# A change to a kernel

A Trainium2 kernel in raw Bass. Each change is traced through the code before it is run; then its result is given, and at the end why.

## The inputs

From the reference program:

~~~python
D_MODEL = 1024
BATCH = 1
SEQ = 512
DEPTH = 2
D_FF = 2816
MLSTM_HEADS = 4
MLSTM_HEAD_DIM = 64
MLSTM_WIDTH = MLSTM_HEADS * MLSTM_HEAD_DIM
MLSTM_CHUNK = 64
SSM_HEADS = 8
SSM_HEAD_DIM = 64
SSM_WIDTH = SSM_HEADS * SSM_HEAD_DIM
SSM_STATE = 128
SSM_GROUPS = 2
SSM_CONV = 4
SSM_CONV_DIM = SSM_WIDTH + 2 * SSM_GROUPS * SSM_STATE
SSM_CHUNK = 128
DIFF_HEADS = 4
DIFF_QK_DIM = 32
DIFF_V_DIM = 64
DIFF_WIDTH = DIFF_HEADS * DIFF_V_DIM
Q_BLOCK = 128
REL_BUCKETS = 32
REL_MAX_DIST = 128
D_MIX = MLSTM_WIDTH + SSM_WIDTH + DIFF_WIDTH
IN_SPLIT_SIZES = (MLSTM_WIDTH, MLSTM_WIDTH, MLSTM_WIDTH, MLSTM_WIDTH, MLSTM_HEADS, MLSTM_HEADS,
                  SSM_WIDTH, SSM_CONV_DIM, SSM_HEADS,
                  2 * DIFF_HEADS * DIFF_QK_DIM, 2 * DIFF_HEADS * DIFF_QK_DIM, DIFF_WIDTH)
D_IN = sum(IN_SPLIT_SIZES)
NORM_EPS = 1e-6
DEPTH_2 = 1
BRANCH_WIDTH = D_MODEL
N_BRANCH = 3
EPS = 1e-6
NEG_INF = -1e30
FORCED = 1e4
LRU_WIDTH = BRANCH_WIDTH
LRU_BLOCKS = 8
def setup_inputs(seed=0):
    out = dict(first_inputs(seed))
    for name, value in second_inputs(seed + 1).items():
        if name != "x":
            out[name + "_2"] = value
    return out
def setup_inputs(seed=0):
    import zlib
    import numpy as np
    out = dict(_drawn_inputs(seed))
    spreads = {}
    factors = {'ssm_conv_b': 3.278,
     'conv_b_2': 3.318,
     'lru_b_gates_2': 64.0,
     'cmp_pos_2': 3.754,
     'gla_norm_2': 3.555,
     'rel_table_2': 3.475}
    for name, (base, spread) in spreads.items():
        noise = np.random.default_rng([zlib.crc32(name.encode()), seed]).standard_normal(out[name].shape)
        drawn = base * np.exp(spread * noise) if base else spread * noise
        out[name] = __import__('jax').numpy.asarray(drawn.astype(out[name].dtype))
    for name, factor in factors.items():
        out[name] = (out[name] * factor).astype(out[name].dtype)
    return out
~~~

## The kernel

This version passes the check below. Parts that the changes do not touch are left out, as marked.

~~~python
from contextlib import ExitStack, contextmanager
import numpy as np
import concourse.bass as bass
from concourse import mybir
F32 = mybir.dt.float32
F32R = mybir.dt.float32r
ACT = mybir.ActivationFunctionType
ALU = mybir.AluOpType
AX = mybir.AxisListType.X
P = 128
SEQ = 512
TT = SEQ // P
# ... lines 13 to 23 left out
class Arena:
    def __init__(self, nc, at, end):
        self.nc, self.at, self.end = nc, at, end
# ... lines 27 to 31 left out
    def fits(self, shape):
        return self.at + self.size(shape) <= self.end
    def sb(self, name, shape, dtype=F32):
        size = self.size(shape)
        assert self.at + size <= self.end, (name, self.at + size - self.end)
        t = self.nc.alloc_sbuf_tensor_at(f"{name}_{self.nc.next_id()}", shape, dtype, offset=self.at)
        self.at += size
        return t
    @contextmanager
    def scope(self):
        at = self.at
        yield self
        self.at = at
# ... lines 45 to 59 left out
        self.sem = ctx.enter_context(nc.semaphore(name))
        self.n = 0
    def at(self, n):
        return self.sem, self.n + n
# ... lines 64 to 66 left out
class Weights:
# ... lines 68 to 113 left out
    def high_to(self, act, t):
        while self.n_high <= min(t, len(self.tiles) - 1):
# ... lines 116 to 120 left out
            act.activation(self.hi[:, s, :, :], self.raw[:, s, :, :], ACT.Copy).then_inc(self.halved[s], 1)
            self.n_high += 1
    def low_to(self, pool, t):
        while self.n_low <= min(t, len(self.tiles) - 1):
            i = self.n_low
            s, n = i % SLOTS, i // SLOTS
            pool.wait_ge(self.halved[s], n + 1)
            pool.tensor_tensor(self.lo[:, s, :, :], self.raw[:, s, :, :], self.hi[:, s, :, :].bitcast(F32), ALU.subtract)\
                .then_inc(self.split[s], 1)
            self.n_low += 1
# ... lines 131 to 157 left out
FIRST_SEMS = {"bias_turned": 1, "logged": 1, "b_ready": 1, "b_moved": 1, "acs_ready": 1, "rowed": 1, "cols_turned": 1, "cols_kept": 1, "floored": 1,
# ... lines 159 to 166 left out
    def __init__(self, a):
        self.bias, self.a_log = a.sb("g_bias", [72, 1]), a.sb("a_log", [72, 1])
        self.m_gain, self.s_gain = a.sb("m_gain", [P, 2]), a.sb("s_gain", [P, 4])
        self.conv_w, self.conv_b = a.sb("conv_w", [P, 8, 4]), a.sb("conv_b", [P, 8])
        self.d_skip = a.sb("d_skip", [P, S_HEADS])
        self.q_gain, self.k_gain = a.sb("q_gain", [P, 1]), a.sb("k_gain", [P, 1])
        self.lam4, self.sub_gain = a.sb("lam4", [P, 4, DF_QK]), a.sb("sub_gain", [P, 1])
        self.lam = a.sb("lam", [P, 2])
class Shared:
    def __init__(self, nc, ctx):
        base = (nc.sbuf_base + 31) // 32 * 32
        end = nc.sbuf_usable_end // 32 * 32
        ctx.enter_context(nc.sbuf_tensor("all", [P, (end - base) // 4 - 8], F32))
        a = Arena(nc, base, end)
        self.nc = nc
        self.on = On(nc)
        self.ps = ctx.enter_context(nc.psum_tensor("ps", [P, 8, BANK], F32))
        self.x_T = a.sb("x_T", [P, KD, SEQ])
        self.rstd = a.sb("rstd", [P, SEQ])
        self.rcol = a.sb("rcol", [P, TT])
        self.gains = a.sb("gains", [P, 3 * LAYERS + 4, KD])
        self.ident = a.sb("ident", [P, P])
# ... lines 189 to 195 stand in the diff
        self.one = a.sb("one", [P, 1])
        self.lam_init = a.sb("lam_init", [P, LAYERS])
        self.params = [Params(a) for _ in range(LAYERS)]
        self.lru_params = LruParams(a)
        self.low = a.at
        self.h_hi = a.sb("h_hi", [P, KD, SEQ], F32R)
        self.h_lo = a.sb("h_lo", [P, KD, SEQ], F32R)
        self.ring = a.at
        self.w = Weights(nc, ctx, a)
        self.work = a.at
        self.end = end - 32
        self.arena = a
        a.end = self.end
        self.over_h = nc.alloc_sbuf_tensor_at("over_h", [P, KD, SEQ], F32, offset=self.low)
        self.sems = self.w.loaded + self.w.halved + self.w.split + self.w.used
        def count(name):
            n = Count(nc, ctx, name)
            self.sems.append(n.sem)
            return n
        self.gain_loaded, self.merged_done, self.first_loaded = (
            count(n) for n in ("gain_loaded", "merged_done", "first_loaded"))
        names = dict.fromkeys(name for sems in (FIRST_SEMS, LRU_SEMS, FRONT_SEMS, NSA_SEMS, GLA_SEMS) for name in sems)
        self.mixer = {name: count("mixer_" + name) for name in names}
        self.lru_loaded = count("lru_loaded")
        self.gains_loaded, self.ident_ready, self.x_loaded, self.rows_written = (
            count(n) for n in ("gains_loaded", "ident_ready", "x_loaded", "rows_written"))
        self.tab_cleared, self.tab_loaded, self.rows_laid = count("tab_cleared"), count("tab_loaded"), count("rows_laid")
        self.closed, self.x_done, self.squared, self.added, self.h_high, self.h_low = (
            count(n) for n in ("closed", "x_done", "squared", "added", "h_high", "h_low"))
        self.summed, self.rooted, self.inverted, self.rcol_turned, self.rcol_ready = (
            count(n) for n in ("summed", "rooted", "inverted", "rcol_turned", "rcol_ready"))
        self.gate_out, self.up_out, self.opened, self.product, self.a_high, self.a_low = (
            count(n) for n in ("gate_out", "up_out", "opened", "product", "a_high", "a_low"))
        self.gates_stored = [count(f"gates_stored{i}") for i in range(2)]
        self.chunk_out, self.token_out = (count(n) for n in ("chunk_out", "token_out"))
# ... lines 231 to 236 stand in the diff
        pool.memset(c.ones[:, :], 1.0)
        pool.memset(c.eps[:, :], EPS)
        pool.memset(c.one[:, :], 1.0)
        for p in c.params:
            pool.memset(p.bias[:, :], 0.0)
            pool.memset(p.a_log[:, :], 0.0)
        pool.drain()
        pool.affine_select(out=c.ident[:, :], in_=c.ident[:, :], compare_op=ALU.not_equal, fill=1.0,
                           base=0, pattern=[[-1, P]], channel_multiplier=1)
        pool.drain().then_inc(c.ident_ready.sem, 1)
        for l in range(LAYERS):
# ... lines 248 to 254 stand in the diff
        pool.affine_select(out=c.bound[:, :], in_=c.bound[:, :], compare_op=ALU.is_ge, fill=MASKED,
# ... lines 256 to 271 stand in the diff
        pool.drain()
def norm_scratch(c):
    a = c.arena
    return a.sb("sq", [P, 2, SEQ]), a.sb("acc", [P, SEQ])
def squares_and_highs(c, act, g, scratch, summed_by_pe=False):
    sq, acc = scratch
    xb, ab = c.x_done.n, c.added.n
    for m in range(KD):
        act.wait_ge(c.x_done.sem, xb + m + 1)
        if m >= 3:
            act.wait_ge(c.added.sem, ab + m - 2 + summed_by_pe)
        act.activation(acc[:, :] if m == 0 else sq[:, m % 2, :], c.x_T[:, m, :], ACT.Square).then_inc(c.squared.sem, 1)
        act.activation(c.h_hi[:, m, :], c.x_T[:, m, :], ACT.Copy, scale=c.gains[:, g, m:m + 1]).then_inc(c.h_high.sem, 1)
def sum_squares(c, pool, scratch):
    sq, acc = scratch
    qb = c.squared.n
    for m in range(1, KD):
        pool.wait_ge(c.squared.sem, qb + m + 1)
        if m > 1:
            pool.drain()
        pool.tensor_tensor(acc[:, :], acc[:, :], sq[:, m % 2, :], ALU.add).then_inc(c.added.sem, 1)
def h_rest(c, dve, g, m):
    dve.wait_ge(c.h_high.sem, c.h_high.n + m + 1)
    dve.scalar_tensor_tensor(out=c.h_lo[:, m, :], in0=c.x_T[:, m, :], scalar=c.gains[:, g, m:m + 1],
                             in1=c.h_hi[:, m, :].bitcast(F32), op0=ALU.mult, op1=ALU.subtract).then_inc(c.h_low.sem, 1)
# ... lines 297 to 302 left out
def finish_norm(c, acc, want_columns):
# ... lines 304 to 311 left out
    def root_on(act):
        act.wait_ge(c.summed.sem, c.summed.n + 1)
        act.activation(c.rstd[:, :], c.ps[:, 7, :], ACT.Sqrt, scale=1.0 / D, bias=c.eps[:, :]).then_inc(c.rooted.sem, 1)
    def columns_on(act):
        act.wait_ge(c.rcol_turned.sem, c.rcol_turned.n + 1)
        act.activation(c.rcol[:, :], c.ps[:, 7, 0:TT], ACT.Copy).then_inc(c.rcol_ready.sem, 1)
# ... lines 318 to 330 left out
def load_x(nc, c, x, g):
    a = c.arena
    with a.scope():
# ... lines 334 to 355 left out
        def _(pool):
            c.w.low_to(pool, 0)
# ... lines 358 to 409 left out
def rows_into_x(c, t0, n, hi, lo, ready, order, free, scale, g, scratch):
# ... lines 411 to 422 left out
    def _(pool):
        w.low_to(pool, t0 + n + 1)
        sum_squares(c, pool, scratch)
    @c.on.vector
    def _(dve):
        dve.wait_ge(c.gains_loaded.sem, c.gains_loaded.n)
        for m in range(KD):
            bank_closed(c, dve, t0 + n - 1, m)
            dve.scalar_tensor_tensor(out=c.x_T[:, m, :], in0=c.ps[:, m, :], scalar=scale, in1=c.x_T[:, m, :],
# ... lines 432 to 448 left out
def ffn(nc, c, acc, scale, g, finish=None, square_on=None):
    w = c.w
    a = c.arena
    t0 = w.take(3 * KF)
    with a.scope():
        a_hi, a_lo = a.sb("a_hi", [P, KF, SEQ], F32R), a.sb("a_lo", [P, KF, SEQ], F32R)
        both = a.sb("both", [P, 4, SEQ])
        gt, up = both[:, 0:2, :], both[:, 2:4, :]
        sum_on, turn_on, root_on, columns_on, invert_on, done = finish_norm(c, acc, False)
        gb, ub, ob, pb, hb, lb = (x.n for x in (c.gate_out, c.up_out, c.opened, c.product, c.a_high, c.a_low))
# ... lines 459 to 462 left out
        def _(pool):
            w.low_to(pool, t0 + 2 * KF + 2)
# ... lines 465 to 477 left out
        def _(act):
            def high(i):
                act.wait_ge(c.product.sem, pb + i + 1)
                act.activation(a_hi[:, i, :], up[:, i % 2, :], ACT.Copy).then_inc(c.a_high.sem, 1)
# ... lines 482 to 492 left out
        def _(dve):
# ... lines 494 to 497 left out
            def low(i):
                dve.wait_ge(c.a_high.sem, hb + i + 1)
                dve.tensor_tensor(a_lo[:, i, :], up[:, i % 2, :], a_hi[:, i, :].bitcast(F32), ALU.subtract)\
# ... lines 501 to 518 left out
        def ready(pe, j):
            pe.wait_ge(c.a_low.sem, lb + j + 1)
# ... lines 521 to 527 left out
        if finish is None:
            rows_into_x(c, *args, scale, g, scratch)
# ... lines 530 to 532 left out
def split_source(c, src, hi, lo):
    sb = c.s_high.n
    @c.on.scalar
    def _(act):
        for k in range(KD):
            act.activation(hi[:, k, :], src[:, k, :], ACT.Copy).then_inc(c.s_high.sem, 1)
    @c.on.vector
    def _(dve):
        for k in range(KD):
            dve.wait_ge(c.s_high.sem, sb + k + 1)
            dve.tensor_tensor(lo[:, k, :], src[:, k, :], hi[:, k, :].bitcast(F32), ALU.subtract).then_inc(c.s_low.sem, 1)
    c.s_high.n += KD
    c.s_low.n += KD
# ... lines 546 to 557 left out
def post_norm(nc, c, args, scratch, mixed, g_post, g=None):
    t0, n, hi, lo, ready, order, free = args
# ... lines 560 to 570 left out
    def _(act):
# ... lines 572 to 574 left out
        for m in range(KD):
            bank_closed(c, act, t0 + n - 1, m)
            act.activation(mixed[:, m, :], c.ps[:, m, :], ACT.Copy, scale=c.gains[:, g_post, m:m + 1])
            if m >= 3:
                act.wait_ge(c.added.sem, ab + m - 2)
            act.activation(acc[:, :] if m == 0 else sq[:, m % 2, :], c.ps[:, m, :], ACT.Square, scale=D ** -0.5)\
                .then_inc(c.squared.sem, 1)
    @c.on.gpsimd
    def _(pool):
        w.low_to(pool, t0 + n + 1)
# ... lines 585 to 640 left out
def store_x(nc, c, out):
    with c.arena.scope() as a:
        xo = a.sb("xo", [P, KD, TT, P])
        xb, tb, kb, sb = (n.n for n in (c.x_done, c.turned, c.kept, c.stored))
# ... lines 645 to 652 left out
        def _(act):
            for k in range(KD):
                act.wait_ge(c.turned.sem, tb + k + 1)
                act.activation(xo[:, k, :, :].rearrange("p t n -> p (t n)"), c.ps[:, k, :], ACT.Copy).then_inc(c.kept.sem, 1)
# ... lines 657 to 676 left out
class BiasRows:
    def __init__(self, nc, c, tables, scratch, scratch_win):
        self.c = c
        a = Arena(nc, c.end - 4 * (32 + BACK + SEQ), c.end)
        self.high = max(32 * i + heads for i, (table, heads) in enumerate(tables))
        self.tab, self.f = a.sb("tab", [self.high, 32]), a.sb("f", [self.high, BACK + SEQ])
        self.parts, at = [], 0
# ... lines 684 to 709 left out
    def write_to(self, sp):
        sp.wait_ge(self.c.rows_laid.sem, 1)
        for table, of, at in self.parts:
            sp.dma_start(self.scratch[at, :], self.f[of, :]).then_inc(self.c.rows_written.sem, 16)
        of = self.parts[1][1]
        end = BACK + WINDOW
        sp.dma_start(self.scratch_win[:, 0:end], self.f[of, 0:end]).then_inc(self.c.rows_written.sem, 16)
        sp.dma_start(self.scratch_win[:, end:end + BACK], self.f[of, 0:BACK]).then_inc(self.c.rows_written.sem, 16)
# ... lines 718 to 720 left out
BACK = P
WINDOW = 256
# ... lines 723 to 768 left out
class FirstMixer:
    def __init__(self, nc, at, end):
        def sb(name, shape, offset, dtype=F32):
            return nc.alloc_sbuf_tensor_at(f"{name}_{nc.next_id()}", shape, dtype, offset=at + offset)
        self.x72, self.cum = sb("x72", [72, SEQ], 0), sb("cum", [72, SEQ], 2048)
# ... lines 774 to 777 left out
        self.a8, self.nbias = small.sb("a8", [72, 1]), small.sb("nbias", [72, 1])
# ... lines 779 to 784 left out
        self.s_sum = small.sb("s_sum", [P, 2, TT])
        self.d_sum, self.m_sum = small.sb("d_sum", [P, 16]), small.sb("m_sum", [P, 16])
        self.d_floor, self.m_floor = small.sb("d_floor", [P, 16]), small.sb("m_floor", [P, 16])
        self.xr = sb("xr", [P, 2, SEQ], 12288)
        self.xs = sb("xs", [P, 4, SEQ], 16384)
        self.dv = sb("dv", [P, TT, 2 * P], 12288)
        self.dqk = sb("dqk", [P, TT, SEQ], 16384)
        self.o, self.mo = sb("o", [P, TT, 2 * P], 16384), sb("mo", [P, TT, 2 * P], 20480)
        self.bc = sb("bc", [P, 4, SEQ], 24576)
        self.mqk = sb("mqk", [P, 4, SEQ], 24576)
        self.xdt = sb("xdt", [P, TT, SEQ], 32768)
        self.z = sb("z", [P, TT, SEQ], 32768)
        self.y = sb("y", [P, TT, SEQ], 40960)
        self.wgt = sb("wgt", [P, 2, TRI], 49152)
        self.mv = sb("mv", [P, TT, M_HEADS, 65], 59392)
        f = 59392 + 4160
        self.qk_T = sb("qk_T", [P, 4, SEQ], f)
        self.tiles = sb("tiles", [P, DF_HEADS, SEQ], f + 8192)
        self.turned = sb("turned", [P, DF_HEADS, SEQ], f + 16384)
        self.q_sq = sb("q_sq", [P, TT, SEQ], f + 16384)
        self.prob = sb("prob", [P, 3, 2, SEQ], f + 16384)
        self.prob_T = sb("prob_T", [P, 2, SEQ], f + 28672)
        self.y_hi, self.y_lo = sb("y_hi", [P, KD, SEQ], f, F32R), sb("y_lo", [P, KD, SEQ], f + 16384, F32R)
# ... lines 808 to 814 stand in the diff
    s = c.mixer
    t0 = w.take(N_TILES + KD)
    fb, kb = c.chunk_out.n, c.token_out.n
    sum_on, turn_on, root_on, columns_on, invert_on, done = finish_norm(c, acc, True)
    ps = c.ps
    ROW, OUT, TURN, D_OUT = 5, 6, 6, 7
    features = [d for d, tile in enumerate(TILES) if tile[0] in BY_FEATURE]
    pairs = [d for d, tile in enumerate(TILES) if tile[0] not in BY_FEATURE and tile[2] == 0]
    unit_at = {d: u for u, d in enumerate(UNIT_AT)}
    def key_of(u):
        return u // 4 if u < 8 else u - 6
    def diff_steps(d):
        return range(4 * (d - DIFF_AT), 4 * (d - DIFF_AT) + 4) if DIFF_AT <= d < DIFF_AT + 5 else ()
    def bank_free(d, bank):
        for e in range(d - 1, -1, -1):
            if e in pairs:
                return c.token_out.at(4 * pairs.index(e) + (2 if bank == 0 else 4))
            if e in features and e % 2 == bank:
                return c.chunk_out.at(features.index(e) + 1)
        return None
    def block(buf, j, t):
        return m.wgt[:, buf, TRI_AT[j] + (t - j) * P:TRI_AT[j] + (t - j + 1) * P]
    def scores_at(j):
        return ps[:, 2 + TRI_AT[j] // BANK, TRI_AT[j] % BANK:TRI_AT[j] % BANK + TRI_W[j]]
    def gain_of(k):
        return p.m_gain[:, k:k + 1] if k < 2 else p.s_gain[:, k - 2:k - 1] if k < 6 else p.lam[:, 1:2]
    @c.on.sync
    def _(sp):
        w.load_to(sp, t0 + 4)
        sp.wait_ge(*c.h_low.at(0))
        sp.wait_ge(*c.rows_written.at(0))
        for h in range(DF_HEADS):
            src = scratch[h, BACK - 127:BACK - 127 + SEQ]
# ... lines 848 to 855 stand in the diff
    def _(pe):
        def dense(d, q):
            kind, i, half = TILES[d]
            t = t0 + d
            if q == 0:
                w.ready(pe, t)
            if kind in BY_FEATURE:
                if q == 0 and d >= 2:
                    pe.wait_ge(*bank_free(d, d % 2))
                for k in (2 * q, 2 * q + 1):
                    if d == 0:
                        pe.wait_ge(*c.h_low.at(k + 1 - KD))
                    for n, (wt, low) in enumerate(w.passes(t, k)):
                        mm = pe.matmul(ps[:, d % 2, :], wt, (c.h_hi, c.h_lo)[low][:, k, :], start=(k == 0 and n == 0),
                                       stop=(k == KD - 1 and n == 2))
            else:
                if half == 0 and q % 2 == 0:
                    pe.wait_ge(*bank_free(d, q // 2))
                hi, lo = w.wide(w.hi, t), w.wide(w.lo, t)
                for k in range(4):
                    for n, (wt, low) in enumerate(((hi, 0), (hi, 1), (lo, 0))):
                        mm = pe.matmul(ps[:, q // 2, (q % 2) * 2 * P:(q % 2 + 1) * 2 * P],
                                       (c.h_hi, c.h_lo)[low][:, 4 * half + k, q * P:(q + 1) * P], wt[:, k, :],
# ... lines 879 to 882 left out
        def turn_gates():
            pe.wait_ge(*s["rowed"].at(1))
            pe.wait_ge(*s["acs_ready"].at(1))
            for t in range(TT):
                at = t * P
                for off, src in ((0, m.neg72), (4, m.x72), (8, m.s72)):
                    mm = pe.transpose(ps[:, ROW, 12 * t + off:12 * t + off + 4], src[0:4, at:at + P], c.ident[0:4, 0:4])
            for t in range(TT):
                at = t * P
                for off, src in ((0, m.x72), (8, m.s72)):
                    mm = pe.transpose(ps[:, 4, 16 * t + off:16 * t + off + 8], src[64:72, at:at + P], c.ident[64:72, 64:72])
            pe.drain().then_inc(s["cols_turned"].sem, 1)
        def turn_xs(t):
            if t == 0:
                pe.wait_ge(*s["silued"].at(4))
            if t == 1:
                pe.wait_ge(*c.rcol_ready.at(1))
            if t >= 2:
                pe.wait_ge(*s["xdt_ready"].at(t - 1))
            for k in range(4):
                mm = pe.transpose(ps[:, 6 + t % 2, k * P:(k + 1) * P], m.xs[:, k, t * P:(t + 1) * P], c.ident[:, :])
            mm.then_inc(s["xs_turned"].sem, 1)
        def row(u):
# ... lines 906 to 919 stand in the diff
            if kind == "ssm" and h % 4:
                return
            if u == 0:
                pe.wait_ge(*s["silued"].at(6))
            else:
                pe.wait_ge(*s["weighed"].at(u))
            if u == 4:
                pe.wait_ge(*s["silued"].at(8))
            if u == 8:
                pe.wait_ge(*c.chunk_out.at(features[-3] and len(features) - 2))
            if u == 10:
                pe.wait_ge(*c.chunk_out.at(len(features)))
            for j in range(TT):
                if kind == "ssm":
                    key, query = m.bc[:, h // 4, j * P:(j + 1) * P], m.bc[:, 2 + h // 4, j * P:]
                else:
                    b = 64 * (h % 2)
                    key, query = m.mqk[b:b + 64, 2 + h // 2, j * P:(j + 1) * P], m.mqk[b:b + 64, h // 2, j * P:]
                mm = pe.matmul(scores_at(j), key, query, start=True, stop=True)
            mm.then_inc(s["scored"].sem, 1)
        def out(u):
            kind, h = UNITS[u]
            pe.wait_ge(*s["weighed"].at(u + 1))
# ... lines 943 to 953 left out
        def turn_qk(k):
# ... lines 955 to 959 left out
            for t in range(TT):
                mm = pe.transpose(ps[:, ROW, t * P:(t + 1) * P], m.dqk[:, t, k * P:(k + 1) * P], c.ident[:, :])
# ... lines 962 to 1100 left out
    def _(act):
        def tokens(d):
# ... lines 1103 to 1106 left out
            for q in range(TT):
                src = ps[:, q // 2, (q % 2) * 2 * P:(q % 2 + 1) * 2 * P]
                func = ACT.Copy
# ... lines 1110 to 1119 left out
                act.activation(dst, src, func, scale=c.rcol[:, q:q + 1]).then_inc(c.token_out.sem, 1)
        def gates():
            act.wait_ge(*s["bias_turned"].at(1))
            act.wait_ge(*c.chunk_out.at(1))
            act.activation(m.l72[:, :], m.x72[:, :], ACT.Abs, bias=p.bias[:, :])
            act.activation(m.s72[:, :], m.x72[:, :], ACT.Relu, bias=p.bias[:, :])
            act.activation(m.a8[:, :], p.a_log[:, :], ACT.Exp)
            act.drain()
            act.activation(m.l72[:, :], m.l72[:, :], ACT.Exp, scale=-1.0)
            act.activation(m.s72[32:36, :], m.x72[32:36, :], ACT.Relu, bias=m.nbias[32:36, :], scale=-1.0)
            act.activation(m.a8[:, :], m.a8[:, :], ACT.Copy, scale=-1.0)
# ... lines 1131 to 1140 left out
        def d_exps(v):
# ... lines 1142 to 1144 left out
            for i in range(2):
                ins = act.activation(m.prob[:, v % 3, i, 0:n], m.prob[:, v % 3, i, 0:n], ACT.Exp, scale=-1.0,
                                     bias=m.nmax[:, v, i:i + 1], accum_out=m.d_total[:, v, i:i + 1])
            ins.then_inc(s["d_exped"].sem, 1)
        def d_lay(v):
# ... lines 1150 to 1154 left out
            act.activation(m.prob_T[:, v % 2, 0:n], ps[:, TURN, 0:n], ACT.Copy).then_inc(s["d_laid"].sem, 1)
        def d_take(half):
            act.wait_ge(*s["d_outed"].at(8 * half + 8))
            for e in range(2):
                h = 2 * half + e
                ins = act.activation(m.o[:, :, h * 64:(h + 1) * 64],
                                     ps[:, D_OUT, e * 256:(e + 1) * 256].rearrange("p (t d) -> p t d", d=64), ACT.Copy)
            ins.then_inc(s["d_taken"].sem, 1)
        def y_high(i):
            k = Y_ORDER[i]
            act.wait_ge(*s["y_turned"].at(i + 1))
            act.activation(m.y_hi[:, k, :], ps[:, Y_BANK[i], :], ACT.Copy, scale=gain_of(k)).then_inc(s["y_high"].sem, 1)
        def s_squares(g):
            act.wait_ge(*s["f_gated"].at(g + 1))
            if g:
                act.drain()
            for t in range(TT):
                act.activation(m.junk[:, t, :], m.y[:, t, g * 256:(g + 1) * 256], ACT.Square,
                               accum_out=m.s_sum[:, g, t:t + 1])
            act.drain()
            act.activation(m.s_sum[:, g, :], m.s_sum[:, g, :], ACT.Sqrt, scale=1.0 / 256, bias=c.eps[:, :])\
                .then_inc(s["f_rooted"].sem, 1)
        act.wait_ge(*c.first_loaded.at(0))
        for d in range(N_TILES + 1):
            w.high_to(act, t0 + d + 2)
            if d == 1:
                root_on(act)
                gates()
            if d >= 1 and TILES[d - 1][2] == 1:
                tokens(d - 1)
            if d == 3:
# ... lines 1186 to 1193 stand in the diff
                act.wait_ge(*s["dotted"].at(1))
                act.activation(m.dots[:, :], m.dots[:, :], ACT.Exp).then_inc(s["dot_exped"].sem, 1)
            if 2 <= d <= 9:
                silu(d - 2)
            if d == 15:
                act.wait_ge(*s["q_summed"].at(2))
                act.activation(m.q_norm[:, :], m.q_norm[:, :], ACT.Sqrt, scale=1.0 / DF_QK, bias=c.eps[:, :])\
                    .then_inc(s["q_rooted"].sem, 1)
            if d == 16:
                for k in range(4):
                    act.wait_ge(*s["q_turned"].at(k + 1))
                    act.activation(m.qk_T[:, k, :], ps[:, ROW, :], ACT.Copy, scale=(p.q_gain if k < 2 else p.k_gain)[:, 0:1])\
                        .then_inc(s["q_kept"].sem, 1)
            if d in unit_at:
                exps(unit_at[d])
            if d in (12, 13):
                i = d - 12
                act.wait_ge(*s["tiles_ready"].at(1))
                act.wait_ge(*c.token_out.at(4 * i + 4))
                act.activation(m.q_sq[:, :, i * 2 * P:(i + 1) * 2 * P], m.dqk[:, :, i * 2 * P:(i + 1) * 2 * P], ACT.Square)\
                    .then_inc(s["q_squared"].sem, 1)
            for k in diff_steps(d):
                if k < 16:
# ... lines 1217 to 1229 left out
            if d - 2 in unit_at and UNITS[unit_at[d - 2]][0] == "mlstm":
                u = unit_at[d - 2]
                act.wait_ge(*s["outed"].at(u + 1))
                act.activation(m.num[:, :, UNITS[u][1], :], ps[:, OUT + u % 2, 0:260].rearrange("p (t n) -> p t n", n=65),
                               ACT.Copy).then_inc(s["taken"].sem, 1)
# ... lines 1235 to 1254 left out
    def _(dve):
# ... lines 1256 to 1265 left out
        def evict(d):
            kind, i, half = TILES[d]
            w.wait_used(dve, t0 + d)
            if kind == "rows":
                ins = dve.tensor_tensor(m.x72[:, :], ps[0:72, d % 2, :], c.rstd[0:72, :], ALU.mult)
            else:
                dst = m.xr[:, (d - 1) % 2, :] if kind == "xbc" else m.mqk[:, i, :]
                ins = dve.tensor_tensor(dst, ps[:, d % 2, :], c.rstd[:, :], ALU.mult)
            ins.then_inc(c.chunk_out.sem, 1)
            if kind == "xbc":
                conv(d - 1)
        def gates_early():
            dve.wait_ge(*s["logged"].at(1))
            dve.tensor_tensor(m.s72[:, :], m.s72[:, :], m.l72[:, :], ALU.add)
            dve.drain()
            dve.tensor_tensor_scan(m.cum[:, :], bcast(c.one[0:72, :], SEQ), m.s72[:, :], 0.0, ALU.mult, ALU.add)\
                .then_inc(s["b_ready"].sem, 1)
        def gates_late():
            dve.wait_ge(*s["b_moved"].at(1))
            ng = m.neg72[0:4, :]
            dve.scalar_tensor_tensor(out=ng, in0=m.s72[0:4, :], scalar=m.nbias[0:4, :], in1=m.x72[0:4, :],
                                     op0=ALU.add, op1=ALU.subtract)
            dve.drain()
# ... lines 1289 to 1294 stand in the diff
            dve.reduce_sum(m.dots[:, :], m.prod[:, :, :], AX).then_inc(s["dotted"].sem, 1)
            dve.tensor_scalar(p.lam[:, 1:2], c.lam_init[:, layer:layer + 1], -1.0, 1.0, ALU.mult, ALU.add)
            dve.drain()
            dve.tensor_tensor(p.lam[:, 1:2], p.lam[:, 1:2], p.sub_gain[:, :], ALU.mult)
            dve.tensor_scalar(p.q_gain[:, :], p.q_gain[:, :], DF_QK ** -0.5, None, ALU.mult)
        def keep_xs(t):
            dve.wait_ge(*s["xs_turned"].at(t + 1))
            src = ps[:, 6 + t % 2, :].rearrange("p (h d) -> p h d", d=S_DIM)
            dt = m.cols[:, t, 16:24].rearrange("p (h o) -> p h o", o=1).to_broadcast([P, S_HEADS, S_DIM])
            skip = p.d_skip[:, :].rearrange("p (h o) -> p h o", o=1).to_broadcast([P, S_HEADS, S_DIM])
            dve.tensor_tensor(m.xdt[:, t, :].rearrange("p (h d) -> p h d", d=S_DIM), src, dt, ALU.mult)
            dve.tensor_tensor(m.y[:, t, :].rearrange("p (h d) -> p h d", d=S_DIM), src, skip, ALU.mult)\
                .then_inc(s["xdt_ready"].sem, 1)
        def args(u):
            kind, h = UNITS[u]
            dve.wait_ge(*s["row_sent"].at(u + 1))
            if u >= 2:
                dve.wait_ge(*s["outed"].at(u - 1))
            for j in range(TT):
                col = m.cols[:, j, 8 + h:9 + h] if kind == "ssm" else m.cols[:, j, h:h + 1]
                ins = dve.scalar_tensor_tensor(out=m.wgt[:, u % 2, TRI_AT[j]:TRI_AT[j] + TRI_W[j]],
                                               in0=ps[:, ROW, j * P:], scalar=col, in1=c.bound[:, 0:TRI_W[j]],
                                               op0=ALU.add, op1=ALU.min)
# ... lines 1318 to 1385 left out
        def y_low(i):
            k = Y_ORDER[i]
            dve.wait_ge(*s["y_high"].at(i + 1))
            dve.scalar_tensor_tensor(out=m.y_lo[:, k, :], in0=ps[:, Y_BANK[i], :], scalar=gain_of(k),
                                     in1=m.y_hi[:, k, :].bitcast(F32), op0=ALU.mult, op1=ALU.subtract)\
# ... lines 1391 to 1393 left out
        for d in range(1, N_TILES + 1):
# ... lines 1395 to 1402 left out
            if d == 6:
                dve.wait_ge(*s["cols_turned"].at(1))
                low = ps[:, ROW, 0:TT * 12].rearrange("p (t n) -> p t n", n=12)
# ... lines 1406 to 1411 left out
                dve.tensor_tensor(m.cols[:, :, 4:8], low[:, :, 4:8], m.cols[:, :, 4:8], ALU.subtract)
# ... lines 1413 to 1416 left out
            if d == 8:
                dve.wait_ge(*s["dot_exped"].at(1))
                dve.scalar_tensor_tensor(out=p.lam[:, 0:1], in0=m.dots[:, 1:2], scalar=m.dots[:, 0:1],
                                         in1=c.lam_init[:, layer:layer + 1], op0=ALU.subtract, op1=ALU.subtract)
# ... lines 1421 to 1533 left out
def lru_branch(nc, c, p, w_gates, acc, merged, a):
    w = c.w
    s = c.mixer
    ps = c.ps
    t0 = w.take(4 * KD)
# ... lines 1539 to 1545 left out
    hb, lb = c.s_high.n, c.s_low.n
# ... lines 1547 to 1554 left out
    def _(pool):
        for d in range(4 * KD):
            w.low_to(pool, t0 + d + 2)
# ... lines 1558 to 1567 left out
    def _(pe):
# ... lines 1569 to 1590 left out
        for k in range(KD):
# ... lines 1592 to 1595 left out
            for j in range(KD):
                if k == 0:
                    pe.wait_ge(c.s_low.sem, lb + j + 1)
# ... lines 1599 to 1603 left out
    def _(act):
        halves = (slice(0, 4), slice(4, 8))
        def high(k):
            act.wait_ge(*s["y_ready"].at(k + 1))
            act.activation(y_hi[:, k, :], xc[:, k, :], ACT.Copy).then_inc(c.s_high.sem, 1)
# ... lines 1609 to 1611 left out
        act.activation(p.z[:, :], p.z[:, :], ACT.Exp, scale=-1.0).then_inc(s["z_ready"].sem, 1)
        for d in range(4 * KD):
# ... lines 1614 to 1624 left out
            if d == 11:
                act.wait_ge(*s["coef"].at(1))
                act.drain()
                for half in halves:
                    for k in range(KD)[half]:
                        ins = act.activation(xa[:, k, :], r[:, k, :], ACT.Tanh, scale=p.s[:, k:k + 1])
                    ins.then_inc(s["tanhed"].sem, 1)
            if d == 12:
                for half in halves:
                    for k in range(KD)[half]:
                        ins = act.activation(r[:, k, :], r[:, k, :], ACT.Exp, scale=p.neg[:, k:k + 1])
                    ins.then_inc(s["exped"].sem, 1)
            if d in (13, 14):
                act.wait_ge(*s["based"].at(4 * (d - 12)))
                half = halves[d - 13]
                act.activation(xa[:, half, :], xa[:, half, :], ACT.Sqrt).then_inc(s["rooted"].sem, 1)
            if d in (15, 17):
                half = (d - 15) // 2
                act.wait_ge(*s["evicted"].at(KD + 4 * half + 4))
                act.activation(ga[:, halves[half], :], ga[:, halves[half], :], ACT.Gelu_apprx_tanh).then_inc(s["gelued"].sem, 1)
# ... lines 1645 to 1652 left out
    def _(dve):
# ... lines 1654 to 1687 left out
        def base(k):
# ... lines 1689 to 1699 left out
        def low(k):
            dve.wait_ge(c.s_high.sem, hb + k + 1)
            dve.tensor_tensor(y_lo[:, k, :], xc[:, k, :], y_hi[:, k, :].bitcast(F32), ALU.subtract).then_inc(c.s_low.sem, 1)
        dve.wait_ge(*c.lru_loaded.at(0))
        for d in range(1, 4 * KD + 1):
# ... lines 1705 to 1721 left out
            if 12 <= d < 16:
                base(2 * d - 24)
                base(2 * d - 23)
# ... lines 1725 to 1731 left out
    for x in (c.gate_out, c.up_out, c.opened, c.s_high, c.s_low):
# ... lines 1733 to 1736 left out
class Nsa:
    def __init__(self, nc, at, end):
        a = Arena(nc, at, end)
        self.other = a.at
        self.w1 = a.sb("w1s", [P, TAPS // 2, HIDDEN])
        self.e = nc.alloc_sbuf_tensor_at(f"e_{nc.next_id()}", [P, 2, N_HEADS, 32], F32, offset=a.at - 4 * 2 * N_HEADS * 32)
# ... lines 1743 to 1753 left out
        self.base = a.sb("base", [P, 2, N_KV, SEQ])
# ... lines 1755 to 1774 left out
def nsa_front(nc, c, n, W, scratch):
    w = c.w
    s = c.mixer
    ps = c.ps
    t0 = w.take(len(FRONT_TILES))
# ... lines 1780 to 1782 left out
    HID, OUT, SCORE, TURN = 2, 4, 2, 6
# ... lines 1784 to 1796 left out
    def _(sp):
# ... lines 1798 to 1810 left out
        for d in range(len(FRONT_TILES)):
            w.load_to(sp, t0 + d + SLOTS)
            if d < 8:
                for h in (2 * d, 2 * d + 1):
# ... lines 1815 to 1817 left out
                    sp.dma_start(n.tile[:, h % 4, :], bass.AP(tensor=src.tensor, offset=src.offset, ap=[[1, P], [1, SEQ]]))\
# ... lines 1819 to 1825 left out
    def _(pool):
        w.low_to(pool, t0 + len(FRONT_TILES) + 2)
# ... lines 1828 to 1835 left out
    def lay(act, qi):
        act.wait_ge(*s["c_turned"].at(qi + 1))
        act.activation(n.p_cmp[:, :, qi * P:(qi + 1) * P], ps[:, TURN, :].rearrange("p (g q) -> p g q", q=P), ACT.Copy)\
            .then_inc(s["c_laid"].sem, 1)
    @c.on.tensor
    def _(pe):
# ... lines 1842 to 1876 left out
        def hidden(i, part):
# ... lines 1878 to 1883 left out
            for l in range(l0, l0 + 8):
                src = n.base[:, i, :, :].rearrange("p g (n l) -> p g n l", l=STRIDE)[:, :, 0:N_CMP, l]
# ... lines 1886 to 1931 left out
    def _(act):
        def tokens(d):
            kind, i, half = FRONT_TILES[d]
            w.wait_used(act, t0 + d)
            for q in range(TT):
                if kind == "gate":
                    dst, src, func = n.gate[:, q, :], ps[:, d % 2, q * 3 * N_HEADS:(q + 1) * 3 * N_HEADS], ACT.Sigmoid
                else:
                    dst, func = (n.v_slc, n.v_win)[i][:, q, :], ACT.Copy
                    src = ps[:, (1 + q // 2) % 2, (q % 2) * 2 * P:(q % 2 + 1) * 2 * P]
                act.activation(dst, src, func, scale=c.rcol[:, q:q + 1]).then_inc(c.token_out.sem, 1)
# ... lines 1943 to 1950 left out
        def keep(i):
            act.wait_ge(*s["c_outed"].at(i + 1))
            if i == 0:
                ins = act.activation(n.k_cmp[:, :, 0:N_CMP], ps[:, OUT, 0:N_KV * N_CMP].rearrange("p (g n) -> p g n", n=N_CMP),
                                     ACT.Copy)
            else:
                ins = act.activation(n.v_cmp[:, :, :], ps[:, OUT + 1, 0:N_KV * N_DIM].rearrange("p (g d) -> p g d", d=N_DIM), ACT.Copy)
            ins.then_inc(s["c_kept"].sem, 1)
        def exps(qi):
            nv = 8 * qi + 7
            act.wait_ge(*s["c_shifted"].at(qi + 1))
            act.activation(n.e[:, qi % 2, :, 0:nv], n.e[:, qi % 2, :, 0:nv], ACT.Exp, scale=N_DIM ** -0.5)\
# ... lines 1963 to 1983 left out
    def _(dve):
# ... lines 1985 to 1991 left out
        def tap(i):
# ... lines 1993 to 1995 left out
            for half in range(2):
                to = slice(64 * half, 64 * half + 64)
                for g in range(N_KV):
# ... lines 1999 to 2002 left out
                    ins = dve.tensor_tensor(n.base[to, i, g, 0:SEQ - half * STRIDE].rearrange("p (n l) -> p n l", l=STRIDE),
# ... lines 2004 to 2008 left out
        def shift(qi):
# ... lines 2010 to 2027 left out
            dve.tensor_tensor(n.e[:, b, :, 0:nv], n.e[:, b, :, 0:nv], wide(n.mx[:, b, :], nv), ALU.subtract)\
                .then_inc(s["c_shifted"].sem, 1)
        def scale(qi):
# ... lines 2031 to 2045 left out
        for d in range(1, len(FRONT_TILES) + 1):
# ... lines 2047 to 2061 left out
            if d == first_v + 2:
                shift(1)
                scale(0)
            if d == first_v + 3:
                shift(2)
                scale(1)
        shift(3)
        scale(2)
        scale(3)
# ... lines 2071 to 2082 left out
    def last_lay(act):
        act.wait_ge(*s["c_turned"].at(0))
        act.activation(n.p_cmp[:, :, 3 * P:], ps[:, TURN, :].rearrange("p (g q) -> p g q", q=P), ACT.Copy)\
# ... lines 2086 to 2098 left out
def nsa_attention(nc, c, n, scratch, scratch_win, gates, late):
    w = c.w
    s = c.mixer
    ps = c.ps
# ... lines 2103 to 2106 left out
    SCORE, TURN, OUT = 2, 4, 6
    t0 = w.take(N)
    gb = c.gate_out.n
    a, other = Arena(nc, n.above, c.end), Arena(nc, n.other, c.end)
# ... lines 2111 to 2120 left out
    def _(sp):
        def tiles(p):
            if p >= 2:
                sp.wait_ge(*s["d_biased"].at(PER * (p - 1)))
            for e, h in enumerate(HEADS_OF[p]):
                for rows, to, n_keys in ((scratch, bias_at, SEQ), (scratch_win, win_at, 3 * P)):
                    src = rows[h, BACK - 127:BACK - 127 + n_keys]
                    sp.dma_start(to[:, p % 2, e, :], bass.AP(tensor=src.tensor, offset=src.offset, ap=[[1, P], [1, n_keys]]))\
# ... lines 2129 to 2144 left out
    def _(pool):
        w.low_to(pool, t0 + N + 2)
# ... lines 2147 to 2212 left out
    def _(dve):
# ... lines 2214 to 2231 left out
        def scale(u):
# ... lines 2233 to 2242 left out
        for k in range(4 * N + 1):
            if k % 4 == 0 and k >= 4:
                evict(k // 4 - 1)
            if 2 <= k < U + 2:
                scale(k - 2)
# ... lines 2248 to 2250 left out
    def _(act):
        def exps(u):
            wide = width(u)
            act.wait_ge(*s["d_biased"].at(u + 1))
            for e in range(2):
                ins = act.activation(neg[:, u % 3, e, 0:wide], neg[:, u % 3, e, 0:wide], ACT.Exp, scale=-1.0,
                                     bias=nmax[:, u % 4, e:e + 1], accum_out=total[:, u % 4, e:e + 1])
            ins.then_inc(s["d_exped"].sem, 1)
        def lay(u):
# ... lines 2260 to 2262 left out
            act.activation(prob_T[:, u % 2, :, 0:width(u)], ps[:, TURN:TURN + 2, 0:width(u)], ACT.Copy)\
                .then_inc(s["d_laid"].sem, 1)
        def keep(p):
            act.wait_ge(*s["d_outed"].at(PER * (p + 1)))
            for e in range(2):
                ins = act.activation(n.q[64 * e:64 * e + 64, p, :], ps[64 * e:64 * e + 64, OUT + e, :], ACT.Copy)
# ... lines 2269 to 2302 left out
class Gla:
    def __init__(self, nc, at, end):
        K = 1024
        def sb(name, shape, offset, dtype=F32):
            return nc.alloc_sbuf_tensor_at(f"{name}_{nc.next_id()}", shape, dtype, offset=at + offset)
# ... lines 2308 to 2319 left out
        a = Arena(nc, at + 96 * K, end)
# ... lines 2321 to 2323 left out
def gla_branch(nc, c, y, merged, W, spilled):
    w = c.w
    s = c.mixer
    ps = c.ps
    m = Gla(nc, c.work, c.end)
    t0 = w.take(len(GLA_TILES))
    ub, ob, gb, kb, hb, lb = c.up_out.n, c.opened.n, c.gate_out.n, c.token_out.n, c.s_high.n, c.s_low.n
# ... lines 2331 to 2363 left out
    def _(pool):
        w.low_to(pool, t0 + len(GLA_TILES) + 2)
    @c.on.tensor
    def _(pe):
        def dense(d, q):
# ... lines 2369 to 2382 left out
            else:
# ... lines 2384 to 2390 left out
                for k in (2 * q, 2 * q + 1):
                    if i == 0 and kind in ("p", "b"):
                        pe.wait_ge(c.s_low.sem, lb + k + 1 + (KD if kind == "b" else 0))
# ... lines 2394 to 2446 left out
        def turn_y(n):
            if n == 0:
                pe.wait_ge(*s["y_made"].at(4))
            if n >= 6:
                pe.wait_ge(c.s_low.sem, lb + KD + n - 5)
# ... lines 2452 to 2478 left out
    def _(act):
        def tokens(d):
# ... lines 2481 to 2483 left out
            for q in range(TT):
                act.activation(dst[:, q, i * 2 * P:(i + 1) * 2 * P], ps[:, q // 2, (q % 2) * 2 * P:(q % 2 + 1) * 2 * P],
                               ACT.Copy, scale=c.rcol[:, q:q + 1]).then_inc(c.token_out.sem, 1)
# ... lines 2487 to 2494 left out
        def exps():
            act.wait_ge(*s["b_ready"].at(1))
            act.activation(m.x[:, :, :], m.x[:, :, :], ACT.Exp, scale=1.0 / 16).then_inc(s["exped"].sem, 1)
            act.activation(m.l[:, :, :], m.b[:, :, :], ACT.Exp, scale=1.0 / 16)
            act.activation(m.decay[:, :, :].rearrange("p h c -> p (h c)"), chunks(m.b[:, :, :])[:, :, G_CHUNK - 1], ACT.Exp,
                           scale=1.0 / 16).then_inc(s["exped"].sem, 1)
            act.drain()
            act.activation(m.b[:, :, :], m.b[:, :, :], ACT.Exp, scale=-1.0 / 16).then_inc(s["exped"].sem, 1)
        def keep_k(t):
# ... lines 2504 to 2506 left out
            act.activation(m.k_end_t[:, t, :, :].rearrange("p h d -> p (h d)"), ps[:, 2 + t, :], ACT.Copy)\
                .then_inc(s["k_kept"].sem, 1)
        def squares(t):
# ... lines 2510 to 2512 left out
            act.activation(m.o[:, :, :].rearrange("p (b e) n -> p b (e n)", b=2), ps[:, O:O + 2, :], ACT.Copy)\
# ... lines 2514 to 2518 left out
            act.activation(m.sums[:, t, :], m.sums[:, t, :], ACT.Sqrt, scale=1.0 / G_DV, bias=c.eps[:, :])\
                .then_inc(s["rooted"].sem, 1)
        def high(n):
            act.wait_ge(*s["y_turned"].at(n + 1))
            act.activation(m.y_hi[:, n, :], ps[:, 2 + n % 6, :], ACT.Copy, scale=m.gain[:, n % 2:n % 2 + 1])\
                .then_inc(c.s_high.sem, 1)
        for k in range(KD):
            act.activation(m.p_hi[:, k, :], y[:, k, :], ACT.Copy).then_inc(c.s_high.sem, 1)
        for d in range(len(GLA_TILES)):
# ... lines 2528 to 2537 left out
            if d == 10:
                act.drain()
                act.activation(m.l[:, :, :], m.l[:, :, :], ACT.Exp, scale=-1.0)
# ... lines 2541 to 2563 left out
    def _(dve):
        def low(k):
            dve.wait_ge(c.s_high.sem, hb + k + 1)
            dve.tensor_tensor(m.p_lo[:, k, :], y[:, k, :], m.p_hi[:, k, :].bitcast(F32), ALU.subtract).then_inc(c.s_low.sem, 1)
# ... lines 2568 to 2575 left out
        def decays():
            dve.wait_ge(*s["logged"].at(1))
            dve.scalar_tensor_tensor(out=m.x[:, :, :], in0=m.x[:, :, :], scalar=0.0, in1=m.l[:, :, :], op0=ALU.min, op1=ALU.subtract)
# ... lines 2579 to 2583 left out
            dve.tensor_tensor(chunks(m.x[:, :, :]), last, chunks(m.b[:, :, :]), ALU.subtract).then_inc(s["b_ready"].sem, 1)
# ... lines 2585 to 2619 left out
        def y_low(n):
            dve.wait_ge(c.s_high.sem, hb + KD + n + 1)
            dve.scalar_tensor_tensor(out=m.y_lo[:, n, :], in0=ps[:, 2 + n % 6, :], scalar=m.gain[:, n % 2:n % 2 + 1],
                                     in1=m.y_hi[:, n, :].bitcast(F32), op0=ALU.mult, op1=ALU.subtract).then_inc(c.s_low.sem, 1)
# ... lines 2624 to 2662 left out
    for x in (c.up_out, c.merged_done, c.s_high, c.s_low):
# ... lines 2664 to 2666 left out
def second_block(nc, c, W, acc, scratch, scratch_win, gates):
# ... lines 2668 to 2670 left out
    with a.scope():
# ... lines 2672 to 2674 left out
        n = Nsa(nc, a.at, a.end)
# ... lines 2676 to 2679 left out
        with a.scope():
# ... lines 2681 to 2683 left out
            sb = c.s_low.n
            c.on.scalar(lambda act: act.wait_ge(c.merged_done.sem, c.merged_done.n))
            split_source(c, merged, c.h_hi, c.h_lo)
            def ready(pe, j):
                pe.wait_ge(c.s_low.sem, sb + j + 1)
# ... lines 2689 to 2765 left out
~~~

## The check

Each version is built for the chip and then run in the instruction-level simulator with its race detector on. The run must end, and the outputs must be finite and agree with the reference within bounds. A version can fail by a data race, a semaphore race, a deadlock, NaN or inf, wrong values, a read of memory that it has not written, or a refusal by the build. The simulator fills memory that was never written with NaN and refuses most reads of bytes that still belong to an earlier tile.

## Change 1, to the kernel above

~~~diff
--- before.py
+++ after.py
@@ -189,7 +189,7 @@
         self.ones = a.sb("ones", [P, P])
         self.bound = a.sb("bound", [P, SEQ])
         self.winmask = a.sb("winmask", [P, P])
-        self.sel = a.sb("sel", [72, 8, P])
+        self.sel = a.sb("sel", [P, 8, P], F32R)
         self.chunkmask = a.sb("chunkmask", [P, P])
         self.scanone = a.sb("scanone", [P, SEQ])
         self.eps = a.sb("eps", [P, 1])
@@ -231,6 +231,7 @@
         self.s_high, self.s_low, self.turned, self.stored, self.scaled, self.kept = (
             count(n) for n in ("s_high", "s_low", "turned", "stored", "scaled", "kept"))
 def consts(nc, c):
+    sel = nc.alloc_sbuf_tensor_at("sel_plain", [P, 8, P], F32, offset=c.work + 65536)
     @c.on.gpsimd
     def _(pool):
         pool.memset(c.ident[:, :], 0.0)
@@ -248,7 +249,7 @@
             pool.memset(c.lam_init[:, l:l + 1], 0.8 - 0.6 * float(np.exp(-0.3 * l)))
         pool.memset(c.bound[:, :], 0.0)
         pool.memset(c.winmask[:, :], 0.0)
-        pool.memset(c.sel[:, :, :], 0.0)
+        pool.memset(sel[:, :, :], 0.0)
         pool.memset(c.chunkmask[:, :], 1.0)
         pool.memset(c.scanone[:, :], 1.0)
         pool.drain()
@@ -256,16 +257,17 @@
                            base=0, pattern=[[1, SEQ]], channel_multiplier=-1)
         pool.affine_select(out=c.winmask[:, :], in_=c.winmask[:, :], compare_op=ALU.is_gt, fill=MASKED,
                            base=0, pattern=[[1, P]], channel_multiplier=-1)
-        pool.affine_select(out=c.sel[:, :, :], in_=c.sel[:, :, :], compare_op=ALU.not_equal, fill=1.0,
-                           base=0, pattern=[[-1, 8], [0, P]], channel_multiplier=1)
+        for b in range(0, P, 32):
+            pool.affine_select(out=sel[:, :, :], in_=sel[:, :, :], compare_op=ALU.not_equal, fill=1.0,
+                               base=-b, pattern=[[-1, 8], [0, P]], channel_multiplier=1)
+            pool.drain()
+        pool.tensor_copy(c.sel[:, :, :], sel[:, :, :])
         m = c.chunkmask[:, :]
         pool.affine_select(out=m, in_=m, compare_op=ALU.is_ge, fill=0.0,
                            base=0, pattern=[[-32, 4], [0, 32]], channel_multiplier=1)
         v = c.scanone[:, :].rearrange("p (c t) -> p c t", t=32)
         pool.memset(v[:, :, 0:1], 0.0)
         pool.drain()
-        pool.affine_select(out=c.sel[:, :, :], in_=c.sel[:, :, :], compare_op=ALU.not_equal, fill=1.0,
-                           base=-64, pattern=[[-1, 8], [0, P]], channel_multiplier=1)
         m = c.chunkmask[:, :]
         pool.affine_select(out=m, in_=m, compare_op=ALU.is_ge, fill=0.0,
                            base=0, pattern=[[32, 4], [1, 32]], channel_multiplier=-1)
@@ -808,7 +810,8 @@
         self.sq = sb("sq_end", [P, TT, 2 * P], 49152)
         self.junk = sb("junk", [P, TT, 2 * P], 12288)
         self.scratch = sb("sq_norm", [P, 2, SEQ], 32768), sb("acc_norm", [P, SEQ], 32768 + 4096)
-        assert at + f + 32768 <= end
+        self.halves = sb("halves", [P, SEQ], f + 32768, F32R)
+        assert at + f + 32768 + 2048 <= end
 def first_mixer(nc, c, p, acc, layer, scratch):
     w = c.w
     m = FirstMixer(nc, c.work, c.end)
@@ -848,8 +851,18 @@
             sp.dma_start(m.turned[:, h, :], bass.AP(tensor=src.tensor, offset=src.offset, ap=[[1, P], [1, SEQ]]))\
                 .then_inc(s["tile_loaded"].sem, 16)
         w.load_to(sp, t0 + N_TILES + KD + SLOTS - 1)
+    sb, lb = c.s_high.n, c.s_low.n
+    c.s_high.n += 3
+    c.s_low.n += 1
     @c.on.gpsimd
     def _(pool):
+        w.low_to(pool, t0 + 6)
+        pool.wait_ge(c.s_high.sem, sb + 3)
+        for r, n in ((64, 8), (0, 4)):
+            pool.drain()
+            ins = pool.tensor_tensor(m.halves[r + 32:r + 32 + n, :], m.x72[r:r + n, :], m.halves[r:r + n, :].bitcast(F32), ALU.subtract)
+        ins.then_inc(c.s_low.sem, 1)
+        pool.drain()
         w.low_to(pool, t0 + N_TILES + KD + 1)
         sum_squares(c, pool, (m.scratch[0], m.scratch[1]))
     @c.on.tensor
@@ -906,14 +919,15 @@
             kind, h = UNITS[u]
             if u == 0:
                 pe.wait_ge(*s["cols_kept"].at(1))
+                pe.wait_ge(c.s_low.sem, lb + 1)
             elif u == 8:
                 pe.wait_ge(*s["d_biased"].at(16))
             else:
                 pe.wait_ge(*s["arged"].at(u))
             if kind == "ssm":
-                mm = pe.matmul(ps[:, ROW, :], c.sel[64:72, h, :], m.x72[64:72, :], start=True, stop=True)
+                mm = pe.matmul(ps[:, ROW, :], c.sel[64:P, h, :], m.halves[64:P, :], start=True, stop=True)
             else:
-                mm = pe.matmul(ps[:, ROW, :], c.sel[0:4, h, :], m.x72[0:4, :], start=True, stop=True)
+                mm = pe.matmul(ps[:, ROW, :], c.sel[0:64, h, :], m.halves[0:64, :], start=True, stop=True)
             mm.then_inc(s["row_sent"].sem, 1)
         def score(u):
             kind, h = UNITS[u]
@@ -1186,8 +1200,13 @@
                 act.wait_ge(*s["b_ready"].at(1))
                 act.activation(m.s72[0:4, :], m.cum[32:36, :], ACT.Copy, scale=-1.0).then_inc(s["b_moved"].sem, 1)
                 act.activation(m.x72[64:72, :], m.cum[64:72, :], ACT.Copy, scale=m.a8[64:72, :]).then_inc(s["acs_ready"].sem, 1)
+                act.wait_ge(c.s_high.sem, sb + 1)
+                act.activation(m.halves[64:72, :], m.cum[64:72, :], ACT.Copy, scale=m.a8[64:72, :]).then_inc(c.s_high.sem, 1)
             if d == 4:
                 columns_on(act)
+            if d == 6:
+                act.wait_ge(*s["rowed"].at(1))
+                act.activation(m.halves[0:4, :], m.x72[0:4, :], ACT.Copy).then_inc(c.s_high.sem, 1)
             if d == 7:
                 act.wait_ge(*s["cols_kept"].at(1))
                 act.activation(m.floor[:, :, :], m.cols[:, :, 4:8], ACT.Exp).then_inc(s["floored"].sem, 1)
@@ -1289,6 +1308,7 @@
             dve.tensor_tensor_scan(m.x72[0:4, :], ng, ng, 0.0, ALU.min, ALU.min)
             dve.drain().then_inc(s["rowed"].sem, 1)
         def lambdas():
+            dve.memset(m.halves[:, :].bitcast(F32), 0.0).then_inc(c.s_high.sem, 1)
             dve.tensor_scalar(m.nbias[:, :], p.bias[:, :], -1.0, None, ALU.mult).then_inc(s["bias_turned"].sem, 1)
             dve.tensor_tensor(m.prod[:, :, :], p.lam4[:, 0:4:2, :], p.lam4[:, 1:4:2, :], ALU.mult)
             dve.drain()
~~~

### Trace

1. Hunks in order.
 - `c.sel` goes from [72, 8, P] F32 to [P, 8, P] F32R; per-partition bytes stay 4096.
 - `consts` gets `sel_plain` at `c.work + 65536`, 4096 bytes; the pool clears it, runs four `affine_select` passes (b = 0, 32, 64, 96) and copies it to `c.sel`. The old base=-64 pass goes.
 - `FirstMixer.halves`, [P, SEQ] F32R, sits at f + 32768 = 96320..98368; the assert grows by 2048.
 - `c.s_high.n` += 3, `c.s_low.n` += 1. The pool runs `low_to(t0 + 6)`, waits `sb + 3`, writes halves[96:104] and halves[32:36], increments s_low.
 - PE `row` waits `lb + 1` at u = 0 and contracts 64 rows of `c.sel` and `m.halves` into bank 5.
 - ACT writes halves[64:72] at d = 3 and halves[0:4] at d = 6.
 - DVE memsets `halves` at the head of `lambdas`.

2. Does `sel` hold the right pattern? The pass with base -b leaves values where p - b - h is not 0 and fills 1.0 at p = b + h. After four passes the ones stand at h, 32+h, 64+h, 96+h. For u = "ssm", h = 3, rows 64:128 hold ones at 67 and 99; for mlstm h = 1, rows 0:64 hold ones at 1 and 33. The halves rows paired with them are 64+h (high), 96+h (rest), h (high) and 32+h (rest). Each product is high + rest, as wanted.

3. Is the scratch ordered inside `consts`? memset of `sel`, then `pool.drain()`, then each pass ends in `pool.drain()`, so the copy reads finished data. The copy is followed by the `pool.drain()` after the scanone memset. PE reads `c.sel` only after `lb + 1`, which the pool raises much later on its own queue, behind that drain.

4. Who else touches work+65536..69632? In `FirstMixer` that is `qk_T` (63552..71744), written at ACT d = 16, and later `y_hi` at the same offset; in `ffn` it lies in `a_lo`. Each write follows matmuls that need weight remainders made by the pool after `consts`. `load_x` allocations are left out; a 16 KiB x and small scratch would not reach 64 KiB, though its exact shapes are not printed.

5. Are the halves complete before PE reads? DVE: memset with `then_inc(c.s_high.sem, 1)` gives sb+1. ACT d = 3: `wait_ge(c.s_high.sem, sb + 1)`, writes 64:72, gives sb+2. ACT d = 6 waits `rowed`, writes 0:4, gives sb+3. No value between can come from another engine, since ACT adds only after DVE has. The pool waits sb+3, writes the two remainders with `pool.drain()` between, and its last one raises s_low to lb+1. The first remainder has been drained before the second starts. Rows 4:32, 36:64, 72:96 and 104:128 stay zero from the memset, so nothing unwritten enters the contraction.

6. Does the pool read settled x72? x72[0:4] is finished by the scan and `dve.drain().then_inc(s["rowed"]...)`, which ACT waits for before raising sb+3. x72[64:72] is ACT's own d = 3 write ahead of its s_high increments; the Trainium skill gives ScalarE a strict FIFO queue, and the completing increment of the same engine comes two instructions later. The high half uses the same product cum × a8, rounded, so the subtraction is a small remainder; two F32R pieces lose little against the former fp32 value, and the ones are exact.

7. Can the pool's new wait lock up? It stops after tile t0+6's remainder. ACT must reach d = 6: it needs `high_to(t0 + 8)`. With four slots tile 8 reuses slot of tile 4, whose split is done and whose use by PE needs only remainders up to 4. `rowed` needs DVE `gates_late`, which waits `b_moved` from ACT d = 3; DVE waits `cols_turned` at d == 6, which PE raises after `rowed`, so `gates_late` comes earlier. ACT's `cols_kept` wait is at d = 7, after the third increment. PE may go through tile 6 meanwhile, then tile 7 needs the pool, now released. `row(0)` waits `cols_kept` and lb+1, neither of which needs a later tile. No cycle shows; the PE call order is left out.

8. Semaphore counts: `y_high` in this mixer is `s["y_high"]`, not `c.s_high`, so totals +3 and +1 match the increments. Later users such as `split_source` start from the raised base, after PE has met lb+1. No foreign increment can meet these waits.

9. Operand rules. PE: [64, P] stationary and [64, 512] moving, starting at 0 or 64, both F32R; output one bank. Pool: two SBUF inputs on the same start partition, output 32 higher, no PSUM. ACT: SBUF to SBUF. DVE memset writes through `.bitcast(F32)`; whether the builder wants every writer of an F32R operand to round is not stated by the Trainium skill. Zeros are exact in any case.

10. Space: `sel` does not grow. `halves` ends at work+98368. `ffn` alone occupies 2×45056 + 8192 = 98304 from its start, and `Gla` puts a further arena at 96 K = 98304 that holds several tiles, more than 64 bytes at any plausible content. The assert therefore should hold.

11. Does the memset collide with old contents? In `ffn`, 96256..98304 is `both[:, 3, :]`, the second `up` buffer, last read by DVE's `low` after ACT's `high`; PE waits for `a_low` before its down matmuls, and DVE waits for those (`bank_closed`) before it reaches its memset. `BiasRows` lies at `c.end - 2688`. If c.end - work is under 101056, it overlaps `halves`, and the DMA read of `f` would need ordering before the memset. The slot count and the order of blocks are left out. If an `ffn` precedes the mixer, as three gains per layer and a `scale` argument suggest, its `both` already covers all but the last 64 bytes of that strip in the passing code. This stays a possibility, not a shown fault.

12. Weighing: dataflow, counts and pattern all close. The riskiest new access is the `halves` memset over the strip near `c.end`; for PE's reading of it, `pe.wait_ge(c.s_low.sem, lb + 1)` closes the order. Residual risks are a race with the bias rows and a builder rule on rounded operands. The forecast is a pass.

Verdict before the run: it passes the check (chance of passing: 66 in 100).

### Result

The version passed the check. It also gave the right result on a Trainium2 chip.

## Why change 1 passed

A near version failed with a data race:

~~~text
RaceCondition: Serialization hazard (Pool instruction with Q7 core 4 reading SBUF partitions 64-79 then Pool instruction with Q7 core 0 reading SBUF partitions 64-79): the earlier instruction is Pool instruction #120 and engine Pool is only synchronized with Pool instructions through #118 when the current instruction issues; two Q7 cores both reading, or both writing, the same 16 SBUF partitions at the same time can corrupt data and hang the Pool engine (seen on trn2 hardware). Make the Pool engine wait for the earlier instruction's completion before it issues the current one.
Earlier instruction:
[cut]
~~~

From that version to this one:

~~~diff
--- before.py
+++ after.py
@@ -860,6 +860,8 @@
         pool.wait_ge(c.s_high.sem, sb + 3)
         for r, n in ((64, 8), (0, 4)):
+            pool.drain()
             ins = pool.tensor_tensor(m.halves[r + 32:r + 32 + n, :], m.x72[r:r + n, :], m.halves[r:r + n, :].bitcast(F32), ALU.subtract)
         ins.then_inc(c.s_low.sem, 1)
+        pool.drain()
         w.low_to(pool, t0 + N_TILES + KD + 1)
         sum_squares(c, pool, (m.scratch[0], m.scratch[1]))
~~~

The change could most easily have broken in the new Pool block of `first_mixer`. `w.low_to(pool, t0 + 6)` runs `tensor_tensor` on operands that, as `low_to` writes them, take every partition from 0, so core 4 reads partitions 64-79. The next compute instruction reads `m.x72[64:72, :]` and `m.halves[64:72, :]`, which start at 64, so core 0 reads them. Two cores then read the same 16 partitions. `pool.wait_ge(c.s_high.sem, sb + 3)` waits on DVE and ACT increments, not on Pool's own completion.

The line that keeps it right is `pool.drain()` at the head of the loop. The near version lacked it, and the message says so: #120 reads 64-79 with core 4, core 0 follows, and Pool is synchronized only through #118. The pair is likely the last `low_to` instruction and the r = 64 subtraction.

The trailing `pool.drain()` covers the other side: the r = 0 subtraction writes `m.halves[32:36, :]` with core 0, and a following full-height instruction covers those partitions with core 2. Its absence alone was not run.

The deciding rule, two cores both reading, or both writing, the same 16 partitions, comes from the message. The Trainium skill supplies that consecutive Pool instructions are not a barrier between Q7 cores.

The trace in hindsight. The forecast was right, but the trace never asked which Q7 core serves a sub-range starting at 64; step 5 used the loop's `pool.drain()` only to order one remainder before the other, and step 12 named the `halves` memset as riskiest.

Step 6 is false in "comes two instructions later": sb + 3 is raised by the d = 6 copy into `m.halves[0:4, :]`, after the d = 3 copy and the `columns_on` and `silu` calls between.

Step 7's "four slots" and PE order rest on left-out lines, as do step 4's `load_x` scratch and step 11's block order. The pass settles, for this check, the doubts of steps 9, 10 and 11 on the rounded operand, space and bias rows. The chip run gave the right result.

To carry over. When a change puts Pool compute on a partition sub-range next to Pool compute that starts at another partition, count the Q7 cores from each operand's start, and check that a `pool.drain()` or a wait on Pool's own completion separates instructions in which different cores touch the same 16 partitions.
